# A change to a kernel

A Trainium2 kernel in Tile. Each change is traced through the code before it is run; then its result is given, and at the end why.

## The inputs

From the reference program:

~~~python
D_MODEL = 1024
BATCH = 1
SEQ = 256
DEPTH = 2
N_HEADS = 8
N_KV_HEADS = 2
HEAD_DIM = 64
Q_PER_KV = N_HEADS // N_KV_HEADS
ATTN_WIDTH = N_HEADS * HEAD_DIM
KV_WIDTH = N_KV_HEADS * HEAD_DIM
N_BRANCH = 3
CMP_LEN = 32
CMP_STRIDE = 16
CMP_HIDDEN = 128
SEL_LEN = 64
SEL_TOPK = 16
N_LOCAL_SEL = 2
WINDOW = 512
Q_BLOCK = 64
CONV_WIDTH = D_MODEL // 2
CONV_KERNEL = 31
MIX_WIDTH = ATTN_WIDTH + CONV_WIDTH
IN_WIDTH = ATTN_WIDTH + 6 * KV_WIDTH + N_HEADS * N_BRANCH + 2 * CONV_WIDTH
ROPE_THETA = 500000.0
ROPE_DIM = HEAD_DIM // 4
D_FF = 7 * D_MODEL // 2
N_EXPERTS = 8
TOP_K = 2
MOE_BLOCK = 128
EPS = 1e-6
GRID_W = 64
CTX_LEN = 256
N_MIXERS = 4
ROPE_THETA_2 = 10000.0
NEG_INF = -1e30
Q_BLOCK_2 = 128
D_FF_2 = -(-(8 * D_MODEL) // (3 * 256)) * 256
SWA_HEADS = D_MODEL // HEAD_DIM
SWA_KV_HEADS = 4
SWA_WINDOW = 128
NA_HEADS = D_MODEL // HEAD_DIM
NA_KH = 8
NA_KW = 16
NA_QCB = 16
NA_SLAB = 2 * NA_KW
POOL_WINDOWS = (2, 4, 8, 16)
POOL_GROUPS = len(POOL_WINDOWS)
def setup_inputs(seed=0):
    out = dict(first_inputs(seed))
    for name, value in second_inputs(seed + 1).items():
        if name != "x":
            out[name + "_2"] = value
    return out
def setup_inputs(seed=0):
    import zlib
    import numpy as np
    out = dict(_drawn_inputs(seed))
    spreads = {}
    factors = {'q_norm_g': 5.591,
     'k_norm_g': 4.055,
     'cmp_pos_k': 7.355,
     'conv_ln_b': 3.106,
     'b_ada_2': 6.117,
     'g_mix_2': 8.0,
     'g_ffn_2': 3.683,
     'swa_g_q_2': 8.0,
     'swa_g_k_2': 8.0,
     'swa_sink_2': 8.0,
     'na_g_q_2': 8.0,
     'na_g_k_2': 8.0,
     'na_rpb_2': 8.0}
    for name, (base, spread) in spreads.items():
        noise = np.random.default_rng([zlib.crc32(name.encode()), seed]).standard_normal(out[name].shape)
        drawn = base * np.exp(spread * noise) if base else spread * noise
        out[name] = jnp.asarray(drawn.astype(out[name].dtype))
    for name, factor in factors.items():
        out[name] = (out[name] * factor).astype(out[name].dtype)
    return out
~~~

## The kernel

This version passes the check below. Parts that the changes do not touch are left out, as marked.

~~~python
from contextlib import ExitStack
import math
import numpy as np
import concourse.bass as bass
import concourse.tile as tile
from concourse import mybir
F32 = mybir.dt.float32
F32R = mybir.dt.float32r
BF16 = mybir.dt.bfloat16
I32 = mybir.dt.int32
AF = mybir.ActivationFunctionType
OP = mybir.AluOpType
AX = mybir.AxisListType
PSUM = bass.MemoryType.PSUM
D = 1024
S = 256
HD = 64
# ... lines 18 to 23 left out
def _const_array():
    parts = []
    pos = 0
    def add(name, a):
        nonlocal pos
        a = np.asarray(a, np.float32).reshape(128, -1)
        CONST_COLS[name] = (pos, pos + a.shape[1])
        pos += a.shape[1]
        parts.append(a)
# ... lines 33 to 53 left out
    for t in range(2):
        tok = t * 128 + p
        for a, ps in enumerate((tok // 64, tok % 64)):
# ... lines 57 to 70 left out
def bc(ap, shape):
    return ap.to_broadcast(shape)
class Net:
# ... lines 74 to 81 left out
        P = lambda name, **kw: ctx.enter_context(tc.tile_pool(name=name, **kw))
# ... lines 83 to 88 left out
    def acc(self, name="acc"):
        return self.ps.tile([128, 512], F32, tag="acc", bufs=4, name=name)
    def mm(self, name="mm", dt=F32):
        return self.ps.tile([128, 512], dt, tag="mm", bufs=4, name=name)
    def load(self, src, pool=None, bufs=0):
# ... lines 94 to 97 left out
        raw = (pool or self.wp).tile([128, 4, 512], F32, tag="raw", bufs=bufs or self.nraw, name="raw")
        k, n = src.shape[0] // 128, src.shape[1]
        self.nc.sync.dma_start(raw[:, :k, :n], src.rearrange("(k p) n -> p k n", p=128))
        return raw
    def slab(self, src, nk, n, name="w"):
        nc = self.nc
        res = []
        for k0 in range(0, nk, 4):
            kk = min(4, nk - k0)
            raw = self.loaded.pop(0) if self.loaded else self.load(src[k0 * 128:(k0 + kk) * 128, :])
            for i in range(0, kk, 2):
                hi = self.wp.tile([128, 2, 512], F32R, tag="whi", bufs=self.nhi, name=name + "_hi")
                lo = self.wp.tile([128, 2, 512], F32R, tag="wlo", bufs=self.nhi, name=name + "_lo")
                nc.scalar.activation(hi[:, :, :n], raw[:, i:i + 2, :n], AF.Copy)
                nc.vector.tensor_tensor(lo[:, :, :n], raw[:, i:i + 2, :n], hi[:, :, :n].bitcast(F32), op=OP.subtract)
                for k in range(2):
                    res.append((hi[:, k, :n], lo[:, k, :n]))
        return res
    def slab256(self, src, name="w"):
        nc = self.nc
        raw = self.wp.tile([128, 4, 512], F32, tag="raw", bufs=self.nraw, name=name + "_raw")
# ... lines 119 to 121 left out
        for i in range(2):
            hl = [self.wp.tile([128, 2, 512], F32R, tag=tag, bufs=self.nhi, name=name + tag) for tag in ("whi", "wlo")]
            self.split(hl[0], hl[1], raw[:, 2 * i:2 * i + 2])
            hi, lo = (y.rearrange("p a (b n) -> p (a b) n", b=2) for y in hl)
# ... lines 126 to 128 left out
        mm = self.nc.tensor.matmul
        mm(out, lh, rh, start=start, stop=False, **kw)
        mm(out, ll, rh, start=False, stop=False, **kw)
        mm(out, lh, rl, start=False, stop=stop, **kw)
# ... lines 133 to 154 left out
    def setup2(self, z):
# ... lines 156 to 159 left out
        for i, nm in enumerate(("above", "below", "tri")):
# ... lines 161 to 255 left out
    def rstd_of(self, ss, shape, n, eng, name="rstd"):
        r = self.small.tile(shape, F32, tag=f"rstd{shape[-1]}", name=name)
        v = self.small.tile(shape, F32, tag=f"var{shape[-1]}", name="var")
        eng.tensor_scalar(v, ss, 1.0 / n, EPS, op0=OP.mult, op1=OP.add)
        self.rsqrt(r, v, *(self.small.tile(shape, F32, tag=f"rs{i}{shape[-1]}", name="rst") for i in "tu"), eng)
        return r
    def rsqrt(self, r, v, t, u, e):
        e.tensor_scalar(r.bitcast(I32), v.bitcast(I32), -0.5, float(0x5F3759DF), op0=OP.mult, op1=OP.add)
        e.tensor_tensor(t, r, r, op=OP.mult)
        e.tensor_tensor(t, t, v, op=OP.mult)
        if e is self.nc.vector:
            e.scalar_tensor_tensor(u, t, -10.0 / 3.0, t, op0=OP.add, op1=OP.mult)
            e.scalar_tensor_tensor(r, u, 5.0, r, op0=OP.add, op1=OP.mult)
            e.scalar_tensor_tensor(t, r, -27.0 / 1024.0, r, op0=OP.mult, op1=OP.mult)
            e.tensor_tensor(t, t, v, op=OP.mult)
            e.scalar_tensor_tensor(r, t, 0.5625, r, op0=OP.add, op1=OP.mult)
        else:
            e.tensor_scalar(u, t, 0.375, -1.25, op0=OP.mult, op1=OP.add)
            e.tensor_tensor(u, u, t, op=OP.mult)
            e.tensor_scalar(u, u, 1.875, None, op0=OP.add)
            e.tensor_tensor(r, r, u, op=OP.mult)
            e.tensor_tensor(t, r, r, op=OP.mult)
            e.tensor_tensor(t, t, v, op=OP.mult)
            e.tensor_scalar(t, t, -0.5, 1.5, op0=OP.mult, op1=OP.add)
            e.tensor_tensor(r, t, r, op=OP.mult)
    def row_rstd(self, x, pool):
        nc = self.nc
        sq = pool.tile([128, D], F32, tag="s4", bufs=3, name="sqj")
        ss = self.small.tile([128, 1], F32, name="ss")
        nc.scalar.activation(sq, x, AF.Square, accum_out=ss)
        return self.rstd_of(ss, [128, 1], D, nc.vector)
    def norm_T(self, xh, xl, srcs, pool=None, tag="xs", bufs=4, tags=None):
        nc = self.nc
        with ExitStack() as es:
            pool = pool or es.enter_context(self.tc.tile_pool(name="norm", bufs=1))
            for h, t0, a, b in srcs:
                xs = [pool.tile([128, D], F32, tag=tags[t] if tags else tag, bufs=1 if tags else bufs, name="xs")
                      for t in range(2)]
                for t in range(2):
                    ss = self.small.tile([128, 1], F32, tag="ss", name="ss")
                    nc.scalar.activation(xs[t], h[:, t], AF.Square, accum_out=ss)
                    r = self.rstd_of(ss, [128, 1], D, nc.vector)
                    nc.vector.tensor_scalar(xs[t], h[:, t], r, None, op0=OP.mult)
                for k in range(0, 8, 2):
                    pt = self.mm("xt")
                    for i in range(2):
                        for t in range(2):
                            o = 256 * i + 128 * t
                            nc.tensor.transpose(pt[:, o:o + 128], xs[t][:, (k + i) * 128:(k + i + 1) * 128], self.ident)
                    dst = [z[:, k:k + 2, t0 * 128:t0 * 128 + 256] for z in (xh, xl)]
                    p2 = pt.rearrange("p (i t) -> p i t", i=2)
                    if b is None:
                        for i in range(2):
                            nc.scalar.activation(dst[0][:, i], p2[:, i], AF.Copy, scale=a[:, k + i:k + i + 1])
                            nc.vector.scalar_tensor_tensor(dst[1][:, i], p2[:, i], a[:, k + i:k + i + 1],
                                                           dst[0][:, i].bitcast(F32), op0=OP.mult, op1=OP.subtract)
# ... lines 312 to 318 stand in the diff
                            nc.vector.tensor_scalar(v[:, i], p2[:, i], a[:, k + i:k + i + 1], b[:, k + i:k + i + 1],
                                                    op0=OP.mult, op1=OP.add)
                    self.split(dst[0], dst[1], v)
    def mcol(self, i, who, part):
        o = 48 * who + 8 * part
        return self.mcols[:, i, o:o + 8]
    def to_T(self, hi, lo, src, t, T=None):
        nc = self.nc
        for h in range(2):
            pt = self.mm("xt")
            for k in range(4):
                nc.tensor.transpose(pt[:, k * 128:(k + 1) * 128], src[:, (4 * h + k) * 128:(4 * h + k + 1) * 128],
                                    self.ident)
            v = pt.rearrange("p (k t) -> p k t", k=4)
            self.split(hi[:, 4 * h:4 * h + 4, t * 128:(t + 1) * 128], lo[:, 4 * h:4 * h + 4, t * 128:(t + 1) * 128], v)
    def brow(self, pool, src, n, tag, bufs=1, eng=None):
        t = pool.tile([128, n], F32, tag=tag, bufs=bufs, name=tag)
        (eng or self.nc.gpsimd).dma_start(t, bass.AP(tensor=src.tensor, offset=src.offset, ap=[[0, 128], [1, n]]))
        return t
    def head_rms(self, pool, v, gains, tag="hsq", bufs=1, eng="PP"):
        nc = self.nc
        H = v.shape[1]
        sq = pool.tile([128, H, HD], F32, tag=tag, bufs=bufs, name="hsq")
        nc.scalar.activation(sq, v, AF.Square)
        ss = self.small.tile([128, H], F32, tag=f"hss{H}", name="hss")
        nc.vector.tensor_reduce(ss, sq, axis=AX.X, op=OP.add)
        r = self.rstd_of(ss, [128, H], HD, self.eng)
        e = [nc.vector if c == "V" else nc.gpsimd for c in eng]
        e[0].tensor_tensor(v, v, bc(r[:, :, None], [128, H, HD]), op=OP.mult)
        for h0, h1, g in gains:
            e[1].tensor_tensor(v[:, h0:h1], v[:, h0:h1], bc(g[:, None, :], [128, h1 - h0, HD]), op=OP.mult)
    def sigmoid_(self, out, x):
        nc = self.nc
        nc.scalar.activation(out, x, AF.Tanh, scale=0.5)
        nc.vector.tensor_scalar(out, out, 0.5, 0.5, op0=OP.mult, op1=OP.add)
    def mixer1(self, l):
        nc, a, tc = self.nc, self.a, self.tc
        P = 128
        x = self.x
        with ExitStack() as es:
            pool = es.enter_context(tc.tile_pool(name=f"mix{l}", bufs=1))
            if l == 0:
                g_row = self.brow(pool, a["attn_norm_g"][l], D, "s4", 3, nc.sync)
            xh = pool.tile([P, 8, S], F32R, tag="xh", name="xh")
            xl = pool.tile([P, 8, S], F32R, tag="xl", name="xl")
            w_in = a["w_in"][l]
            if l:
                self.norm_T(xh, xl, [(x, 0, self.col[("attn_norm_g", 1)], None)], pool, "s4", 3)
            for t in range(2 - 2 * l):
                r = self.row_rstd(x[:, t], pool)
                xs = pool.tile([P, D], F32, tag="s4", bufs=3, name="xs")
                nc.vector.scalar_tensor_tensor(xs, x[:, t], r, g_row, op0=OP.mult, op1=OP.mult)
                self.to_T(xh, xl, xs, t)
# ... lines 372 to 376 left out
            w0 = self.slab(w_in[:, 512:1024], 8, 512, "wkv")
            for t, pt in enumerate(self.proj_tok(w0, xh, xl, range(2), 512)):
# ... lines 379 to 385 left out
            w0 = self.slab(w_in[:, 1024:1304], 8, 280, "wkw")
            for t, pt in enumerate(self.proj_tok(w0, xh, xl, range(2), 280)):
# ... lines 388 to 390 left out
            w0 = self.slab(w_in[:, 0:512], 8, 512, "wq")
            for t, pt in enumerate(self.proj_tok(w0, xh, xl, range(2), 512)):
                nc.scalar.activation(pr[:, t, 0:8].rearrange("p h d -> p (h d)"), pt, AF.Copy)
            fill = self.conv(l, pool, xh, xl, mc)
            def steps(i):
                for _ in range(self.pre[i]):
# ... lines 397 to 401 left out
            for t in range(2):
                self.head_rms(pool, pr[:, t], [(0, 8, qg), (8, 10, kg[:, 64:128]), (10, 12, kg[:, 128:192])], "s4", 3)
                self.rope16(pool, pr[:, t], self.rope1[:, 0, t], self.rope1[:, 1, t], P)
                hl = pool.tile([P, 8, 2, HD], F32R, tag="s4", bufs=3, name="hl")
                self.split(hl[:, :, 0], hl[:, :, 1], pr[:, t, 0:8])
                for g in range(2):
                    pt = self.mm("qt", F32R)
                    for h in range(4):
                        nc.tensor.transpose(pt[:, h * P:(h + 1) * P], hl[:, 4 * g + h].rearrange("p a d -> p (a d)"),
# ... lines 411 to 426 left out
            mah, mal = (pool.tile([P, 4, S], F32R, name="ma" + i) for i in "hl")
            pc = self.compressed(pool, qT, kcT, gt)
            def pair(c):
# ... lines 430 to 432 left out
                def pv(heads):
                    po = self.mm("po")[:, :S]
                    q = slice(32 * c, 32 * c + 32)
# ... lines 436 to 439 left out
                    for j in range(2):
                        o = slice(64 * j, 64 * j + 64)
# ... lines 442 to 448 left out
            f = [(h[:, k], l[:, k]) for h, l in m for k in range(h.shape[1])]
            for n, t, b in self.last_tok(lambda o: self.slab(a["w_out"][l][:, o], 8, 512, "wo"), f, (0, 1)):
# ... lines 451 to 453 left out
        P = 128
# ... lines 455 to 482 left out
    def mm3w(self, out, wh, wl, xh, xl, start, stop, **kw):
        mm = self.nc.tensor.matmul
        mm(out, wh, xh, start=start, stop=False, **kw)
        mm(out, wh, xl, start=False, stop=False, **kw)
        mm(out, wl, xh, start=False, stop=stop, **kw)
# ... lines 488 to 490 left out
    def rope16(self, pool, v, cos, sin, np_):
        nc = self.nc
        H = v.shape[1]
# ... lines 494 to 504 left out
    def attn1_head(self, pool, h, kv, qT, kT, gt):
        nc = self.nc
        P = 128
# ... lines 508 to 511 left out
        for t in range(2):
            w = P * (t + 1)
            sc = self.acc("sc").rearrange("p (b k) -> p b k", b=2)
            nc.tensor.matmul(sc[:, :, :w], qT[:, h, t * P:(t + 1) * P], kT[:, kv, 0, :, :w], start=True, stop=False)
            for b in range(2):
                nc.tensor.matmul(sc[:, b, t * P:(t + 1) * P], self.identb, self.aboveb, start=False, stop=False,
                                 skip_group_check=True)
            nc.tensor.matmul(sc[:, :, :w], qT[:, h, t * P:(t + 1) * P], kT[:, kv, 1, :, :w], start=False, stop=True)
            nc.vector.tensor_reduce(mx[:, t], sc[:, :, :w], axis=AX.X, op=OP.max)
            scs.append(sc)
        nc.vector.tensor_scalar(mx, mx, -0.125, None, op0=OP.mult)
        o = (slice(0, P), slice(P, 384))
# ... lines 524 to 534 left out
        P = 128
# ... lines 536 to 544 left out
    def compress(self, l, pool, cv, kg):
        nc, a = self.nc, self.a
        P = 128
# ... lines 548 to 564 left out
        for i, nm in enumerate(("k", "v")):
# ... lines 566 to 575 left out
        part = pool.tile([P, 256], F32, tag="sg", bufs=1, name="hidp")
# ... lines 577 to 581 left out
        for i, nm in enumerate("kvv"):
# ... lines 583 to 631 left out
        P = 128
# ... lines 633 to 641 left out
        for g in range(8):
            for q in range(4):
                nc.tensor.matmul(pt[32 * q:32 * q + 32, :S], ws[:, 8 * q + g, :], rep[:, q, 4 * g:4 * g + S],
                                 start=g == 0, stop=g == 7, tile_position=(0, 32 * q))
        nc.scalar.activation(y[:, j], pt[:, :S], AF.Identity, bias=self.col[("conv_b", l)][:, j:j + 1])
    def conv(self, l, pool, xh, xl, parts):
        nc = self.nc
        P = 128
        w_in = self.a["w_in"][l]
        hp = pool.tile([P, 4, 288], F32, name="hpad")
        nc.gpsimd.memset(hp[:, :, :30], 0.0)
        nc.gpsimd.memset(hp[:, :, 286:], 0.0)
        y = pool.tile([P, 4, S], F32, tag="pr", name="cy")
        for j in range(4):
            if j % 2 == 0:
                wa, wg = (self.slab256(w_in[:, o + 128 * j:o + 128 * j + 256], "wu") for o in (1304, 1816))
            pt = self.acc("glu")
            for o, w in ((0, wa), (256, wg)):
                for k in range(8):
                    js = slice(j % 2 * P, j % 2 * P + P)
                    self.mm3w(pt[:, o:o + S], w[k][0][:, js], w[k][1][:, js], xh[:, k, :], xl[:, k, :], k == 0, k == 7)
            sg = pool.tile([P, S], F32, tag="sg", bufs=1, name="sg")
            nc.scalar.activation(sg, pt[:, 256:512], AF.Tanh, scale=0.5)
            nc.vector.scalar_tensor_tensor(hp[:, j, 30:286], sg, 1.0, pt[:, 0:256], op0=OP.add, op1=OP.mult)
            yield
            if j:
                self.conv_taps(l, pool, hp, y, j - 1)
                yield
        self.conv_taps(l, pool, hp, y, 3)
        yield
        pm = self.mm("cmean")
        for j in range(4):
            nc.tensor.matmul(pm[:, :S], self.mean512, y[:, j], start=j == 0, stop=j == 3)
        nc.vector.tensor_tensor(y, y, bc(pm[:, None, :S], [P, 4, S]), op=OP.subtract)
        sq = pool.tile([P, 4, S], F32, tag="s4", bufs=3, name="csq")
        nc.scalar.activation(sq, y, AF.Square)
        pv = self.mm("cvar")
        for j in range(4):
            nc.tensor.matmul(pv[:, :S], self.mean512, sq[:, j], start=j == 0, stop=j == 3)
        rs = pool.tile([P, 4, S], F32, tag="s4", bufs=3, name="crs")
        nc.vector.tensor_scalar(rs[:, 1], pv[:, :S], EPS, None, op0=OP.add)
        self.rsqrt(rs[:, 0], rs[:, 1], rs[:, 2], rs[:, 3], nc.vector)
        rs = rs[:, 0]
        nc.vector.tensor_tensor(y, y, bc(rs[:, None, :], [P, 4, S]), op=OP.mult)
        for j in range(4):
            nc.vector.tensor_scalar(y[:, j], y[:, j], self.col[("conv_ln_g", l)][:, j:j + 1],
                                    self.col[("conv_ln_b", l)][:, j:j + 1], op0=OP.mult, op1=OP.add)
        nc.scalar.activation(sq, y, AF.Tanh, scale=0.5)
        nc.vector.tensor_scalar(sq, sq, 0.5, 0.5, op0=OP.mult, op1=OP.add)
        nc.vector.tensor_tensor(y, y, sq, op=OP.mult)
# ... lines 692 to 718 stand in the diff
        P = 128
        x = self.x
        with tc.tile_pool(name="ffn1", bufs=1) as pool:
            xh = pool.tile([P, 8, S], F32R, name="xh")
            xl = pool.tile([P, 8, S], F32R, name="xl")
            yield self.asteps[0]
            self.norm_T(xh, xl, [(x, 0, self.col[("ffn_norm_g", 0)], None)], pool, "s4", 3)
            wg, wu, wd = a["ffn_w_gate"][0], a["ffn_w_up"][0], a["ffn_w_down"][0]
            acc = [[self.acc(f"y{t}{n}") for n in range(2)] for t in range(2)]
            ns = DFF // 512
            def down(s, hh, hl):
                for n in range(2):
                    w = self.slab(wd[s * 512:(s + 1) * 512, n * 512:(n + 1) * 512], 4, 512, "wd")
                    yield 0
                    for t in range(2):
                        for k in range(4):
                            self.mm3(acc[t][n], hh[:, k, t * P:(t + 1) * P], hl[:, k, t * P:(t + 1) * P], w[k][0],
                                     w[k][1], s == 0 and k == 0, s == ns - 1 and k == 3)
            prev = None
            for s in range(ns):
                hh = pool.tile([P, 4, S], F32R, tag="hh", bufs=2, name="hh")
                hl = pool.tile([P, 4, S], F32R, tag="hl", bufs=2, name="hl")
                c = slice(s * 512, (s + 1) * 512)
                sg = self.slab(wg[:, c], 8, 512, "wg")
                yield self.asteps[1][s]
                su = self.slab(wu[:, c], 8, 512, "wu")
                yield 0
                self.ffn_in(xh, xl, sg, su, S, hh, hl, pool)
                if prev:
                    yield from down(*prev)
                prev = (s, hh, hl)
            yield from down(*prev)
            for t in range(2):
                for n in range(2):
                    xs = x[:, t, n * 512:(n + 1) * 512]
                    nc.vector.tensor_tensor(xs, acc[t][n], xs, op=OP.add)
    def moe(self, tok, prep):
        nc, a, tc = self.nc, self.a, self.tc
        P = 128
        x = self.x
        wg, wu, wd = a["moe_w_gate"][0], a["moe_w_up"][0], a["moe_w_down"][0]
        with tc.tile_pool(name="moe", bufs=1) as pool:
            raws = [(w[0], h, c) for c in (0, 512) for w in (wg, wu) for h in (0, 512)]
            raws += [(wd[0], 0, 0), (wd[0], 0, 512), (wg[0], 0, 1024), (wg[0], 512, 1024)]
            def ahead(n):
                for _ in range(n):
                    w, h, c = raws.pop(0)
                    loaded.append(self.load(w[h:h + 512, c:c + 512]))
            loaded = []
            self.more, self.turn = pool, -1
# ... lines 769 to 774 left out
            with tc.tile_pool(name="route", bufs=1) as rp:
                xh = rp.tile([P, 8, S], F32R, name="xh")
                xl = rp.tile([P, 8, S], F32R, name="xl")
                for h in range(2):
                    for t in range(2):
# ... lines 780 to 782 left out
                        o = slice(t * P, (t + 1) * P)
                        self.split(xh[:, 4 * h:4 * h + 4, o], xl[:, 4 * h:4 * h + 4, o], pt.rearrange("p (k t) -> p k t", k=4))
                rs = []
                for t in range(2):
# ... lines 787 to 789 left out
                    rs.append(self.rstd_of(ss, [P, 1], D, nc.vector))
                self.route(rp, xh, xl, rs, gate, pos, cnt)
# ... lines 792 to 796 left out
            w0 = self.slab(wg[0][:, :512], 8, 512, "wg")
# ... lines 798 to 803 left out
            with tc.tile_pool(name="experts", bufs=1) as ep:
                self.experts(pool, ep, th, tl, pos, gate, oh, xe, w0, prep)
            self.more = None
    def overflow(self, th, tl, pos, gate, cnt):
        nc, a, tc = self.nc, self.a, self.tc
        P = 128
        x = self.x
        wg, wu, wd = a["moe_w_gate"][0], a["moe_w_up"][0], a["moe_w_down"][0]
        ns = DFF // 512
        most = nc.values_load(cnt[0:1, 0:1], min_val=0, max_val=S)
        with tc.If(most > P):
            with tc.tile_pool(name="over", bufs=1) as pool:
                no = pool.tile([P, 1], F32, name="no")
                nc.vector.memset(no, -1.0)
                with tc.For_i(0, NE, 1) as e:
# ... lines 819 to 823 left out
                    for i, z in enumerate((pos, gate)):
# ... lines 825 to 837 left out
                    for k in range(8):
                        pt = self.mm("xe")[:, :P]
                        for n, (z, t) in enumerate(((th, 0), (th, 1), (tl, 0), (tl, 1))):
# ... lines 841 to 844 left out
                    y = [self.acc("oy") for _ in range(2)]
                    dyn = lambda w, r, c: w[bass.ds(e, 1), r, c].rearrange("o k n -> (o k) n")
                    def weights(src):
                        raw = self.load(src, pool, 1)
                        for k in range(4):
                            wh, wl = (pool.tile([P, 512], F32R, name="ow" + y) for y in "hl")
                            self.split(wh, wl, raw[:, k])
                            yield wh, wl
                    for s in range(ns):
                        c = slice(s * 512, (s + 1) * 512)
                        h = pool.tile([P, 512], F32, name="oh_")
                        for w_, first in ((wg, True), (wu, False)):
                            pt = self.mm("gu")
                            for k0 in range(0, 8, 4):
                                for k, w in enumerate(weights(dyn(w_, slice(k0 * P, (k0 + 4) * P), c)), k0):
                                    self.mm3(pt, eh[:, k], el[:, k], *w, k == 0, k == 7)
                            if first:
                                nc.scalar.activation(h, pt, AF.Silu)
                            else:
                                nc.vector.tensor_tensor(h, h, pt, op=OP.mult)
                        hh = pool.tile([P, 4, P], F32R, tag="ohh", name="ohh")
                        hl = pool.tile([P, 4, P], F32R, tag="ohl", name="ohl")
# ... lines 867 to 869 left out
                        self.split(hh, hl, pt.rearrange("p (j t) -> p j t", j=4))
                        for n in range(2):
                            for k, w in enumerate(weights(dyn(wd, c, slice(n * 512, (n + 1) * 512)))):
                                self.mm3(y[n], hh[:, k], hl[:, k], *w, s == 0 and k == 0,
                                         s == ns - 1 and k == 3)
                    yh, yl = (pool.tile([P, 4, P], F32R, tag=y, name=y).rearrange("p j t -> p (j t)") for y in ("ohh", "ohl"))
                    for n in range(2):
                        o = slice(n * 512, (n + 1) * 512)
# ... lines 878 to 884 left out
    def route(self, rp, xh, xl, rs, gate, pos, cnt):
        nc, a = self.nc, self.a
        P = 128
        pl = self.mm("lgT")
        for k in range(8):
            for i, z in enumerate((xh, xl)):
# ... lines 891 to 905 left out
        nc.vector.tensor_tensor(m64(eq), m64(eq), bc(self.c["before"][:, None, :], [P, 2, 64]), op=OP.mult)
# ... lines 907 to 934 left out
    def gather(self, pool, th, tl, pos, e):
        nc = self.nc
        P = 128
# ... lines 938 to 943 left out
        for k in range(0, 8, 2):
            pt = self.mm("xe")
            for i in range(2):
                o = slice(i * 256, (i + 1) * 256)
                for n, (z, t) in enumerate(((th, 0), (th, 1), (tl, 0), (tl, 1))):
# ... lines 949 to 954 left out
    def experts(self, xpool, pool, th, tl, pos, gate, oh, xe, w0, prep):
        nc, a = self.nc, self.a
        P = 128
        x = self.x
        wg, wu, wd = a["moe_w_gate"][0], a["moe_w_up"][0], a["moe_w_down"][0]
# ... lines 960 to 969 left out
        def proj(w, e):
            pt = self.mm("gu")
# ... lines 972 to 975 left out
        def turn(s, h):
            hh = pool.tile([P, 4, P], F32R, tag="hh", bufs=2, name="hh")
            hl = pool.tile([P, 4, P], F32R, tag="hl", bufs=2, name="hl")
# ... lines 979 to 981 left out
            self.split(hh, hl, pt.rearrange("p (j t) -> p j t", j=4))
            return hh, hl
        def down(e, s, hT):
            if s == 0:
                ya[e] = [self.acc("y0"), self.acc("y1")]
            hh, hl = hT
            for n in range(2):
                w = self.slab(wd[e][s * 512:(s + 1) * 512, n * 512:(n + 1) * 512], 4, 512, "wd")
                for k in range(4):
                    self.mm3(ya[e][n], hh[:, k, :], hl[:, k, :], w[k][0], w[k][1], s == 0 and k == 0,
                             s == ns - 1 and k == 3)
        def combine(e):
            yh = pool.tile([P, D], F32R, tag="yh", bufs=1, name="yh")
            yl = pool.tile([P, D], F32R, tag="yl", bufs=1, name="yl")
            for n in range(2):
                o = slice(n * 512, (n + 1) * 512)
                self.split(yh[:, o], yl[:, o], ya[e][n])
            for n in range(2):
                o = slice(n * 512, (n + 1) * 512)
# ... lines 1001 to 1007 left out
        for e in range(NE):
# ... lines 1009 to 1012 left out
            for s in range(ns):
                c = slice(s * 512, (s + 1) * 512)
                pg = proj(w0 or self.slab(wg[e][:, c], 8, 512, "wg"), e)
                w0 = None
                h = pool.tile([P, 512], F32, tag="h", bufs=2, name="h")
                nc.scalar.activation(h, pg, AF.Silu)
# ... lines 1019 to 1022 left out
                pu = proj(self.slab(wu[e][:, c], 8, 512, "wu"), e)
# ... lines 1024 to 1032 left out
    def ada_setup(self):
# ... lines 1034 to 1036 left out
        sg = const.tile([128, 16], F32, name="condsg")
        i0 = self.col["c"]
        both = self.cols[:, self.col_at["c"]:self.col_at["c"] + 16]
        self.sigmoid_(sg, both)
        nc.vector.tensor_tensor(self.cond[:, :, 0:2].rearrange("p k i -> p i k"),
                                both.rearrange("p (i k) -> p i k", i=2), sg.rearrange("p (i k) -> p i k", i=2),
# ... lines 1043 to 1095 left out
    def mod_row(self, pool, i, who, part, tag, bufs):
        return self.brow(pool, self.mod[i, who, part * D:(part + 1) * D], D, tag, bufs)
    def proj_tok(self, w, xh, xl, tiles, n):
        bk = [self.acc("pj") for _ in tiles]
        for k in range(len(w)):
            for b, t in zip(bk, tiles):
                self.mm3(b[:, :n], xh[:, k, t * 128:(t + 1) * 128], xl[:, k, t * 128:(t + 1) * 128], w[k][0], w[k][1],
                         k == 0, k == len(w) - 1)
        return bk
    def parts(self, pool, y, i):
        h, l = (pool.tile(y.shape, F32R, name=f"part{i}{c}") for c in "hl")
        for k in range(y.shape[1]):
            self.split(h[:, k], l[:, k], y[:, k])
        return h, l
    def last_tok(self, weights, f, tiles):
        for n in range(2):
            o = slice(n * 512, (n + 1) * 512)
            w = weights(o)
            for ts in (tiles,) if n == 0 else [(t,) for t in tiles]:
                bk = [self.acc("pj") for _ in ts]
                for k in range(len(w)):
                    for b, t in zip(bk, ts):
                        z = slice(t * 128, (t + 1) * 128)
                        self.mm3(b, f[k][0][:, z], f[k][1][:, z], w[k][0], w[k][1], k == 0, k == len(w) - 1)
                for b, t in zip(bk, ts):
                    yield o, t, b
    def proj256(self, w, xs, order, dst):
        for n in order:
            b = self.acc("pj")
            xh, xl = xs[n]
            for t in range(2):
                if t or n != order[0]:
                    yield
                o = slice(t * 128, (t + 1) * 128)
                for k in range(8):
                    self.mm3(b[:, 256 * t:256 * t + 256], xh[:, k, o], xl[:, k, o], w[k][0], w[k][1], k == 0, k == 7)
# ... lines 1132 to 1147 left out
    def all(gen):
        for _ in gen:
            pass
    @staticmethod
    def pipeline(units, fill, steps, lead=0):
        last, n = None, 0
        for _ in range(lead):
            next(fill, None)
        u = next(units)
        while u:
            probs, pv = u
            p = probs()
            for _ in range(steps[n % len(steps)]):
# ... lines 1161 to 1167 left out
    def heads_pv(self, pool, out, v, p, chunks, perm, first, last):
        P = 128
        for i in range(0, chunks, 2):
            z = []
            for j in range(2):
# ... lines 1173 to 1176 left out
                z.append(pool.tile([P, 512], F32, tag="pT", bufs=self.npT, name="pT"))
                self.copy_pT(z[-1], pt)
            for k in range(2):
                self.pair(out, [v(i + k, j) for j in range(2)], [y[:, 256 * k:256 * k + 256] for y in z], first and i + k == 0,
# ... lines 1181 to 1183 left out
    def swa(self, hc, xc):
        nc, a, tc = self.nc, self.a, self.tc
        P = 128
        x = self.x
        with ExitStack() as es:
            pool = es.enter_context(tc.tile_pool(name="swa", bufs=1))
            xs = [[pool.tile([P, 8, 256], F32R, tag=z + "l", name=z) for z in ("xh", "xl")], xc]
            self.norm_T(*xs[0], [(x, 0, self.mcol(0, 0, 1), self.mcol(0, 0, 0))])
# ... lines 1192 to 1225 left out
            def units():
                for g in range(4):
                    while g not in q:
                        next(fill)
                    if g % 2 == 0:
                        m.append(main.tile([P, 4, 512], F32, tag="xhl" if g else "m", name="m"))
# ... lines 1232 to 1245 left out
            def pair(g, c, kT, qr):
# ... lines 1247 to 1255 left out
                for ctx in range(2):
                    def probs(ctx=ctx):
                        return [self.swa_probs(pool, 4 * g + 2 * c + j, ctx, qT[:, j], kT, sink, nsink) for j in range(2)]
                    def pv(p, ctx=ctx):
                        if not ctx:
                            po.append(self.mm("po"))
# ... lines 1262 to 1267 left out
            def both():
                more, n = self.ada(main, 1), 0
                for _ in queries():
# ... lines 1271 to 1282 left out
            m = [self.parts(pool, y, i) for i, y in enumerate(m)]
            gl = self.mod_row(pool, 0, 0, 2, "gl", 1)
            gc = self.mod_row(pool, 0, 1, 2, "gc", 1)
            f = [(h[:, k], l[:, k]) for h, l in m for k in range(h.shape[1])]
            for n, t, b in self.last_tok(lambda o: self.slab(a["swa_w_o_2"][0][:, o], 8, 512, "wo"), f, (2, 3, 0, 1)):
                self.gated_add(pool, (x, hc)[t // 2][:, t % 2, n], b, (gl, gc)[t // 2][:, n])
# ... lines 1289 to 1293 left out
    def swa_probs(self, pool, hg, ctx, q, kT, sink, nsink):
        nc = self.nc
        P = 128
        mx, sm, es = (self.small.tile([P, 2], F32, tag=f"a{i}", name=i) for i in ("mx", "sm", "es"))
        sc, p = [], []
        for t in range(2):
            if not (ctx and t):
                bank, pb = self.acc("sc"), pool.tile([P, 512], F32, tag="p", bufs=self.np, name="p")
            o = slice(256 * t, 256 * t + 256) if ctx else slice(0, 512)
            s = bank[:, o]
            p.append(pb[:, o])
            qt = q[:, (2 * ctx + t) * P:(2 * ctx + t + 1) * P]
            nc.tensor.matmul(s, qt, kT[:, 0, 256 * ctx:], start=True, stop=False)
            if not ctx:
                nc.tensor.matmul(s[:, 128 - 128 * t:256 - 128 * t], self.identb, (self.aboveb, self.belowb)[t], start=False,
                                 stop=False, skip_group_check=True)
# ... lines 1310 to 1312 left out
            sc.append(s)
        if ctx:
            nc.vector.tensor_reduce(mx, bank.rearrange("p (t k) -> p t k", t=2), axis=AX.X, op=OP.max)
# ... lines 1316 to 1324 left out
    def na(self, hc):
        nc, a, tc = self.nc, self.a, self.tc
        P = 128
        x = self.x
        with ExitStack() as es:
            pool = es.enter_context(tc.tile_pool(name="na", bufs=1))
            xs = [[pool.tile([P, 8, 256], F32R, tag=z + "lc"[who], name=z) for z in ("xh", "xl")] for who in range(2)]
            for who, h in ((1, hc), (0, x)):
                self.norm_T(*xs[who], [(h, 0, self.mcol(1, who, 1), self.mcol(1, who, 0))])
# ... lines 1334 to 1346 left out
            def projections():
# ... lines 1348 to 1356 left out
                for g in range(1, 4):
                    kr, qr, vr = (main.tile([P, n, 4, HD], F32, tag=nm, bufs=2, name=nm)
                                  for nm, n in (("kr", 4), ("qr", 2), ("vr", 4)))
                    for z, y, gain in ((1, kr, gk), (0, qr, gq)):
                        n = y.shape[1]
# ... lines 1362 to 1369 left out
            def units():
                for g in range(4):
                    while g not in qkv:
                        next(fill)
                    if g % 2 == 0:
                        m.append(main.tile([P, 4, 256], F32, tag="xhl" if g else "m", name="m"))
# ... lines 1376 to 1401 left out
                self.split(kl[:, :, :, 0], kl[:, :, :, 1], kr[:, :, 2 * c:2 * c + 2])
                for h in range(2):
                    pt = self.mm("kt", F32R)
                    for t in range(4):
                        nc.tensor.transpose(pt[:, t * P:(t + 1) * P], kl[:, t, h].rearrange("p a d -> p (a d)"), self.identr)
                    nc.scalar.copy(kT[:, h], pt.bitcast(F32))
                def probs():
                    return [self.na_probs(pool, qT[:, h], kT[:, h], nb[:, h]) for h in range(2)]
                def pv(p):
                    po = self.mm("po")[:, :256]
                    self.heads_pv(pool, po, lambda k, h: vr[:, k, 2 * c + h],
                                  [lambda t, k, y=y: y[t][:, P * k:P * k + P] for y in p], 4, self.c["flip"], True, True)
                    nc.vector.tensor_copy(m[g // 2][:, 2 * (g % 2) + c, :], po)
                return probs, pv
            fill = projections()
            self.pipeline(units(), fill, self.nsteps, self.nlead)
            es2.close()
            pool = es.enter_context(tc.tile_pool(name="na_o", bufs=1))
            m = [self.parts(pool, y, i) for i, y in enumerate(m)]
            gl = self.mod_row(pool, 1, 0, 2, "gl", 1)
            f = [(h[:, k], l[:, k]) for h, l in m for k in range(h.shape[1])]
            for n, t, b in self.last_tok(lambda o: self.slab(a["na_w_o_2"][0][:, o], 8, 512, "wo"), f, (0, 1)):
                self.gated_add(pool, x[:, t, n], b, gl[:, n])
    def na_probs(self, pool, q, kT, nb):
        nc = self.nc
        P = 128
        mx, sm = (self.small.tile([P, 2], F32, tag=f"a{i}", name=i) for i in ("mx", "sm"))
        sc, p = [], []
        for t in range(2):
            s = self.acc("sc")
            p.append(pool.tile([P, 512], F32, tag="p", bufs=self.np, name="p"))
            for i in range(2):
                nc.tensor.matmul(s, q[:, i, t * P:(t + 1) * P], kT, start=i == 0, stop=i == 1)
            nc.vector.tensor_tensor(s[:, :256], s[:, :256], nb[:, 2 - 2 * t:6 - 2 * t].rearrange("p m k -> p (m k)"), op=OP.add)
            nc.vector.tensor_reduce(mx[:, t:t + 1], s, axis=AX.X, op=OP.max)
            sc.append(s)
        nc.vector.tensor_scalar(mx, mx, -1.0, None, op0=OP.mult)
        for t in range(2):
            nc.scalar.activation(p[t], sc[t], AF.Exp, bias=mx[:, t:t + 1], accum_out=sm[:, t:t + 1])
        nc.vector.reciprocal(sm, sm)
        for t in range(2):
            nc.vector.tensor_scalar(p[t], p[t], sm[:, t:t + 1], None, op0=OP.mult)
        return p
    def ffn2(self, i, hc):
        nc, a, tc = self.nc, self.a, self.tc
        P = 128
        T = 512 if hc is not None else 256
        nt = T // P
        x = self.x
        with ExitStack() as es:
# ... lines 1452 to 1461 stand in the diff
            cuts = [(c, min(512, DFF2 - c)) for c in range(0, DFF2, 512)]
            last = len(cuts) - 1
            def down(s, c, n, hh, hl):
                for o in (slice(0, 512), slice(512, 1024)):
                    w = self.slab(wd[c:c + n, o], n // P, 512, "wd")
                    yield 1
                    for t, b in enumerate(self.proj_tok(w, hh, hl, range(nt), 512)):
                        if s == 0:
                            nc.vector.tensor_copy(y[:, t, o], b)
                        else:
                            nc.vector.tensor_tensor(y[:, t, o], b, y[:, t, o], op=OP.add)
            todo = [(t, slice(o, o + 512)) for o in (0, 512) for t in range(nt)]
            def gated(s, n):
                for t, o in [todo.pop(0) for _ in range(n) if s == last and todo]:
                    self.gated_add(pool, res(t, o), y[:, t, o], g[t // 2][:, o])
            prev = []
# ... lines 1478 to 1490 stand in the diff
                if 0 < s < last:
                    yield from down(*prev.pop(0))
            f = [(hh[:, k], hl[:, k]) for _, _, n, hh, hl in prev for k in range(n // P)]
            c = prev[0][1]
            for o, t, b in self.last_tok(lambda o: self.slab(wd[c:, o], (DFF2 - c) // P, 512, "wd"), f,
                                         (2, 3, 0, 1) if nt > 2 else (0, 1)):
                self.gated_add(pool, res(t, o), b, g[t // 2][:, o])
                if i == 1:
                    nc.sync.dma_start(self.out[0, t * P:(t + 1) * P, o], x[:, t, o])
    @staticmethod
    def weave(main, filler):
        for n in main:
            for _ in range(n):
                next(filler, None)
# ... lines 1505 to 1510 stand in the diff
    pre, msteps = (0, 6, 0), (1, 1, 1, 1)
    nsteps = (7, 6, 6, 6, 6, 6, 0, 0)
    lead, nlead = 8, 12
    def run(self, stage=99, first=1):
        nc, a = self.nc, self.a
        self.nraw, self.nhi = 3, 5
        self.setup()
        if first > 1:
            with self.tc.tile_pool(name="setup", bufs=1) as pool:
                self.setup2(pool.tile([128, 1152], F32, name="setup"))
        for st in range(first, 9):
            if st > stage or st in (4, 5) and st != first:
                continue
            self.eng = nc.gpsimd if st in self.POOL else nc.vector
            if st == 1:
                self.weave(self.mixer1(0), iter(()))
            elif st == 2:
                with self.tc.tile_pool(name="ada0", bufs=1) as pool:
                    self.weave(self.ffn1(), self.ada(pool, 0, 4))
            elif st == 3 or st == first == 4:
                if st == 3:
                    self.weave(self.mixer1(1), iter(()))
                if stage > 3:
                    self.hc = self.ctx.enter_context(self.tc.tile_pool(name="ctxp", bufs=1)).tile([128, 2, D], F32, name="hc")
                    with self.tc.tile_pool(name="tokens", bufs=1) as tok:
                        xc = []
                        def prep(pool):
                            if not pool:
                                nc.sync.dma_start(self.hc, a["ctx_2"][0].rearrange("(t p) d -> p t d", p=128))
                                return
                            xc.extend(tok.tile([128, 8, 256], F32R, tag=z, bufs=1, name="ctx" + z) for z in ("th", "tl"))
                            self.norm_T(*xc, [(self.hc, 0, self.mcol(0, 1, 1), self.mcol(0, 1, 0))], pool, tags=("yh", "yl"))
                        self.moe(tok, prep if stage > 4 else None)
                        if stage > 4:
                            self.swa(self.hc, xc)
            elif st == 6:
                with self.tc.tile_pool(name="ada1", bufs=1) as pool:
                    self.weave(self.ffn2(0, self.hc), iter(()))
            elif st == 7:
                self.na(self.hc)
            elif st == 8:
                self.weave(self.ffn2(1, None), iter(()))
        if stage >= 8:
            return
        ov = self.out[0].rearrange("(t p) d -> p t d", p=128)
        for t in range(2):
            nc.sync.dma_start(ov[:, t], self.x[:, t])
def body(tc, args, out, stage=99, first=1):
    with ExitStack() as ctx:
        Net(tc, ctx, args, out).run(stage, first)
_INS = ["x", "positions", "attn_norm_g", "ffn_norm_g", "w_in", "w_out", "q_norm_g", "k_norm_g", "cmp_pos_k", "cmp_w1_k",
        "cmp_w2_k", "cmp_pos_v", "cmp_w1_v", "cmp_w2_v", "conv_w", "conv_b", "conv_ln_g", "conv_ln_b", "ffn_w_gate",
        "ffn_w_up", "ffn_w_down", "moe_router", "moe_w_gate", "moe_w_up", "moe_w_down", "c_2", "ctx_2", "c_ctx_2",
        "w_ada_2", "b_ada_2", "g_mix_2", "g_ffn_2", "w_gate_up_2", "w_down_2", "swa_w_qkv_2", "swa_g_q_2",
        "swa_g_k_2", "swa_sink_2", "swa_w_o_2", "na_w_qkv_2", "na_g_q_2", "na_g_k_2", "na_rpb_2", "na_w_o_2"]
def kernel(**inputs):
# ... lines 1567 to 1570 left out
    for name in _INS + ["consts"]:
        v = np.ascontiguousarray(CONSTS if name == "consts" else inputs[name])
        arrays[f"in_{name}_dram"] = v
        args[name] = nc.dram_tensor(f"in_{name}_dram", v.shape, mybir.dt.from_np(v.dtype), kind="ExternalInput").ap()
# ... lines 1575 to 1579 left out
~~~

## The check

Each version is built for the chip and then run in the instruction-level simulator with its race detector on. The run must end, and the outputs must be finite and agree with the reference within bounds. A version can fail by a data race, a semaphore race, a deadlock, NaN or inf, wrong values, a read of memory that it has not written, or a refusal by the build. The simulator fills memory that was never written with NaN and refuses most reads of bytes that still belong to an earlier tile. Tile gives a tile its slot at its first write; tiles of one tag take their slots in the order in which the code first writes them, while other ready work may be reordered; a deadlock over slots is found when the kernel is built.

## Change 1, to the kernel above

~~~diff
--- before.py
+++ after.py
@@ -312,7 +312,7 @@
                         continue
                     v = pool.tile([128, 2, 256], F32, tag="v", bufs=2, name="v")
                     for i in range(2):
-                        if k % 4 == 0:
+                        if k in self.onact:
                             nc.scalar.activation(v[:, i], p2[:, i], AF.Identity, scale=a[:, k + i:k + i + 1],
                                                  bias=b[:, k + i:k + i + 1])
                         else:
@@ -692,27 +692,30 @@
         mh, ml = (pool.tile([P, 4, S], F32R, tag=tag, name="mc" + tag) for tag in ("xh", "xl"))
         self.split(mh, ml, y)
         parts.append((mh, ml))
-    def ffn_in(self, xh, xl, wg, wu, T, hh, hl, pool, cut=False):
-        nc = self.nc
-        P = 128
-        nj = wg[0][0].shape[-1] // P
+    def ffn_banks(self, T, n):
+        per = 512 // T
+        return [b[:, i * T:(i + 1) * T] for b in [self.mm("gu") for _ in range(0, n, per)] for i in range(per)]
+    def ffn_gu(self, bk, w, xh, xl, T, o, first):
+        for k in range(8):
+            for j, b in enumerate(bk):
+                js = slice(j * 128, (j + 1) * 128)
+                self.mm3w(b[:, o], w[k][0][:, js], w[k][1][:, js], xh[:, k, o], xl[:, k, o],
+                          first and k == 0 and j % (512 // T) == 0, k == 7, skip_group_check=True)
+    def ffn_in(self, xh, xl, wg, wu, T, hh, hl, pool, bk=None):
+        nc = self.nc
+        nj = wg[0][0].shape[-1] // 128
         si = []
         for w in (wg, wu):
-            per = 512 // T
-            bk = [b[:, i * T:(i + 1) * T] for b in [self.mm("gu") for _ in range(0, nj, per)] for i in range(per)]
-            for o in (slice(256, 512), slice(0, 256)) if cut and w is wg else (slice(0, T),):
-                for k in range(8):
-                    for j in range(nj):
-                        js = slice(j * P, (j + 1) * P)
-                        self.mm3w(bk[j][:, o], w[k][0][:, js], w[k][1][:, js], xh[:, k, o], xl[:, k, o],
-                                  k == 0 and j % per == 0 and not (cut and w is wg and o.start == 0), k == 7,
-                                  skip_group_check=True)
+            o = slice(0, 256 if bk else T)
+            b = bk or self.ffn_banks(T, nj)
+            self.ffn_gu(b, w, xh, xl, T, o, not bk)
+            bk = None
             for j in range(nj):
                 if w is wg:
-                    si.append(pool.tile([P, T], F32, tag="silu", bufs=4, name="silu"))
-                    nc.scalar.activation(si[j], bk[j], AF.Silu)
+                    si.append(pool.tile([128, T], F32, tag="silu", bufs=4, name="silu"))
+                    nc.scalar.activation(si[j], b[j], AF.Silu)
                 else:
-                    nc.vector.tensor_tensor(si[j], si[j], bk[j], op=OP.mult)
+                    nc.vector.tensor_tensor(si[j], si[j], b[j], op=OP.mult)
                     self.split(hh[:, j, :T], hl[:, j, :T], si[j])
     def ffn1(self):
         nc, a, tc = self.nc, self.a, self.tc
@@ -1452,10 +1455,17 @@
             pool = es.enter_context(tc.tile_pool(name=f"ffn2{i}x", bufs=1))
             xh = pool.tile([P, 8, T], F32R, name="xh")
             xl = pool.tile([P, 8, T], F32R, name="xl")
-            self.norm_T(xh, xl, [(h, 2 * who, self.mcol(i, who, 4), self.mcol(i, who, 3)) for who, h in ((1, hc), (0, x))
-                                 if h is not None])
+            wgu, wd = a["w_gate_up_2"][i], a["w_down_2"][i]
+            sg = bk = None
+            for who, h in ((1, hc), (0, x)):
+                if h is None:
+                    continue
+                self.norm_T(xh, xl, [(h, 2 * who, self.mcol(i, who, 4), self.mcol(i, who, 3))])
+                if who:
+                    sg = self.slab(wgu[:, :512], 8, 512, "wg")
+                    bk = self.ffn_banks(T, 4)
+                    self.ffn_gu(bk, sg, xh, xl, T, slice(256, 512), True)
             pool = es.enter_context(tc.tile_pool(name=f"ffn2{i}", bufs=1))
-            wgu, wd = a["w_gate_up_2"][i], a["w_down_2"][i]
             g = [self.brow(pool, self.mod[i, who, 5 * D:6 * D], D, f"g{who}", 1, nc.sync) for who in range(nt // 2)]
             y = pool.tile([P, nt, D], F32, name="y")
             res = lambda t, o: (x, hc)[t // 2][:, t % 2, o]
@@ -1478,13 +1488,13 @@
             for s, (c, n) in enumerate(cuts):
                 hh = pool.tile([P, 4, T], F32R, tag="hh", bufs=2, name="hh")
                 hl = pool.tile([P, 4, T], F32R, tag="hl", bufs=2, name="hl")
-                sg = self.slab(wgu[:, c:c + n], 8, n, "wg")
+                sg = s == 0 and sg or self.slab(wgu[:, c:c + n], 8, n, "wg")
                 yield 1
                 gated(s, 3)
                 su = self.slab(wgu[:, DFF2 + c:DFF2 + c + n], 8, n, "wu")
                 yield 1
                 gated(s, 3)
-                self.ffn_in(xh, xl, sg, su, T, hh, hl, pool, s == 0 and nt > 2)
+                self.ffn_in(xh, xl, sg, su, T, hh, hl, pool, bk if s == 0 else None)
                 yield 1
                 gated(s, 2)
                 prev.append((s, c, n, hh, hl))
@@ -1505,6 +1515,7 @@
         for _ in filler:
             pass
     POOL = (1, 3)
+    onact = (0, 2, 4, 6)
     asteps = 1, (2, 2, 2, 2, 2, 2, 0)
     nextra = 6
     steps, ratio = (3, 2, 2, 2, 3, 2, 2, 2, 2, 2, 2, 1, 1, 1, 1, 1), 0.6
~~~

### Trace

1. Hunks in order.
- Hunk 1 (`norm_T`): `k % 4 == 0` becomes `k in self.onact`. It selects the engine that reads PSUM `p2` (tag "mm") and writes `v`.
- Hunk 2: `ffn_in` is split into `ffn_banks` (allocates tag "mm" tiles), `ffn_gu` (matmuls) and `ffn_in` with an optional `bk`. It touches the start flags and the column slice `o`.
- Hunk 3 (`ffn2`): one `norm_T` call becomes two, context first. Between them come `slab` (tags "raw", "whi", "wlo"), `ffn_banks(T, 4)` and `ffn_gu` on columns 256:512. `wgu, wd` move up.
- Hunk 4: trip `s == 0` reuses `sg` and passes `bk`.
- Hunk 5: `onact = (0, 2, 4, 6)`.

2. Hunks 1 and 5. The loop is `for k in range(0, 8, 2)`, so k = 0, 2, 4, 6, all in `onact`. Every `v[:, i]` now comes from `nc.scalar.activation(..., AF.Identity, scale=a[...], bias=b[...])`, which is `p2*a + b`, equal up to rounding to the VectorE branch with `op0=OP.mult, op1=OP.add`. The source is fp32 PSUM, the target fp32 SBUF, and the scale and bias are [128,1] columns, all legal for ScalarE. `onact` is a class attribute, defined before use. Only the balance of engines changes.

3. Hunk 2 with `bk=None` (`ffn1`, `ffn2(1, None)`, and trips s > 0). `o = slice(0, T)`, `first = True`, and the start flag is `k == 0 and j % (512 // T) == 0`. For T = 256, per = 2, so j = 0 and j = 2 start, and j = 1 and j = 3 share those banks on columns 256:512. The Trainium skill, page "PSUM — Partial Sum Buffer", states that a first matmul clears the written-bits of the whole bank, and that a later group on disjoint columns then overwrites where the bits are clear. The flags match that idiom. The last cut has DFF2 = 2816, so c = 2560, n = 256, nj = 2: one bank for T = 256 and two for T = 512. `range(0, n, per)` gives those counts. These paths issue the old instruction sequence.

4. Hunk 4, expression `s == 0 and sg or self.slab(...)`. For i = 1, `hc` is None, `sg` stays None, and the slab is loaded; `bk` is None. For i = 0 and s = 0 the non-empty list `sg` is reused. For s = 1 to 5 the first operand is False and a fresh slab is loaded. The first cut is (0, 512), which agrees with `wgu[:, :512]`.

5. Values for i = 0, T = 512, per = 1. `ffn_banks(512, 4)` returns four whole "mm" tiles. The context `norm_T` has t0 = 2 and writes `xh[:, k:k+2, 256:512]`; `ffn_gu` then reads `xh[:, k, 256:512]`, already written. Each bank gets start at k = 0. Later `ffn_in` runs `o = slice(0, 256)` with `first = not bk = False`, so these matmuls overwrite where the bits were cleared by the earlier start. `bk = None` follows, and the `wu` trip takes fresh banks over 0:512. The arithmetic holds provided the four tiles keep their banks in between.

6. Can the four `bk` tiles keep their banks while the second `norm_T` runs? The tag is defined by `self.ps.tile([128, 512], dt, tag="mm", bufs=4, name=name)`. `self.mm("gu")` and `self.mm("xt")` differ only in name, so both draw on the same 4 slots. The order of first writes in `ffn2(0, hc)` is:
- context `norm_T`: `pt` for k = 0, 2, 4, 6, four tiles, each released after its two activations read it;
- `ffn_gu` at k = 0: j = 0, 1, 2, 3 first write the four `bk` tiles, which take all 4 slots;
- second `norm_T` (who = 0): `pt = self.mm("xt")` at k = 0, first written by `nc.tensor.transpose(pt[:, o:o + 128], ...)`, needs a fifth slot.

7. When does a `bk` slot come free? The last access of `bk[j]` is `nc.scalar.activation(si[j], b[j], AF.Silu)` in `ffn_in`. It reads all 512 columns, so it follows the matmuls on columns 0:256. Those read `xh[:, k, 0:256]` and `xl[:, k, 0:256]`. Those columns are written by `self.split(dst[0], dst[1], v)` in the second `norm_T` with t0 = 0, and `v` is made from `p2`, a view of the `pt` that has no slot. The chain closes on itself: `pt` needs a slot, the slot needs the Silu, the Silu needs the matmuls on 0:256, the matmuls need `xh[:, 0:2, 0:256]`, and those need `pt`.

8. Could reordering break the chain? Tiles of one tag are first written in code order, so the four `bk` first writes precede the transpose into `pt`. The second `norm_T` cannot run its transposes ahead of them. No `bk` tile has a shorter life, since j = 0 to 3 all need the k = 0 matmul on columns 0:256. The old code finished both norms before it allocated any "gu" bank, which is why 4 slots sufficed. Stage 6 calls `self.ffn2(0, self.hc)` with `hc` set, so this path is built. The cycle is present on every schedule.

9. Weight slots. The early `slab(..., 8, 512)` makes 4 "whi" and 4 "wlo" tiles with `bufs=self.nhi`, set to 5 in `run`. They stay live until the matmuls on 0:256. The second `norm_T` uses neither tag, so they add nothing to the chain of step 7. `su` takes the fifth slot and its other tiles follow the release of `sg`, whose last reads do not depend on `su`. Any later change of `nhi`, and the state of `self.loaded`, lie in omitted lines.

10. Space. The "norm" pool is now opened twice in turn with the same tags ("xs" 4 × 4 KiB, "v" 2 × 2 KiB), and the slab uses existing tags of `wp`. SBUF does not grow. PSUM remains 4 "acc" plus 4 "mm" slots, which is the 8 banks, so no spare bank exists for `pt`. `wgu` is now defined before its first use in hunk 3.

11. Weighing. Hunks 1, 2, 4 and 5 keep values and operands legal. Hunk 3 holds all four "mm" slots across a `norm_T` that needs an "mm" slot to produce the input of the matmuls that free them. This fault is certain and does not depend on data. A deadlock over slots is found when the kernel is built, so it comes before any simulated access. The forecast is a deadlock in stage 6, at the first transpose of the second `norm_T` in `ffn2(0, hc)`.

Verdict before the run: it deadlocks (chance of passing: 3 in 100).

### Result

The version deadlocked.

~~~text
DeadlockException: Deadlock detected!
Tile wu_hi_19432 (needed by I-19434, InstActivation from kernel.py::111) is waiting for a slot of tag 'whi' of pool 'weights' (bufs=5); all of that tag's slots are held by wg_hi_19220, wg_hi_19224, wg_hi_19230, wg_hi_19234, wu_hi_19428.
Tile raw_19674 (needed by I-19675, InstDMACopy from kernel.py::100) is waiting for a slot of tag 'raw' (without tag= or offset=, a tile's tag is its name) of pool 'weights' (bufs=3); all of that tag's slots are held by raw_19426, raw_19436, raw_19664.
Tile xt_19375 (needed by I-19376, InstMatmult from kernel.py::304) is waiting for a slot of tag 'mm' of pool 'psum' (bufs=4); all of that tag's slots are held by gu_19238, gu_19239, gu_19240, gu_19241.
If the tiles on a line above must be live at the same time, raise bufs= for their tag or give some of them another tag.
  line 1587, in kernel: with tile.TileContext(nc) as tc:
~~~

## Trying a fix

Steps 6 and 7 found this fault: xt_19375 waits for tag 'mm' while gu_19238 to gu_19241 hold bufs=4. The whi and raw lines are followers. The early banks need slots that norm_T never uses; tag "acc" has four, next needed only by `down`.

~~~diff
--- before.py
+++ after.py
@@ -1464,5 +1464,5 @@
                 if who:
                     sg = self.slab(wgu[:, :512], 8, 512, "wg")
-                    bk = self.ffn_banks(T, 4)
+                    bk = [self.acc("gu") for _ in range(4)]
                     self.ffn_gu(bk, sg, xh, xl, T, slice(256, 512), True)
             pool = es.enter_context(tc.tile_pool(name=f"ffn2{i}", bufs=1))
~~~

With T = 512 each early bank is one whole "acc" tile, so shapes and start flags stay. All four "mm" slots remain for the second norm_T. The "acc" slots come free at the Silu reads of trip 0, before `proj_tok` in `down` asks for four at trip 1. The whi wait then ends when the matmuls on columns 0:256 release sg. No tile is added. The remaining risk is in omitted lines or in a fault that the deadlock hid. Chance of passing: 90 in 100.

The patched version passed the check.

The run confirms that moving the four early banks to tag "acc" ends the deadlock and that the outputs pass; the patched version was not run on a chip. The patch cures the fault and keeps all of the change but the tag of those banks, the early context matmuls included. What it gives up is "acc" slots: all four are held until the Silu reads of trip 0. `onact` was not tested alone.

## Why change 1 failed

The rule comes from the code and the message: tiles live together cannot outnumber `bufs` of their tag, and a tile that is needed to release the holders must not wait behind them. Before the change both norms ran before any "gu" bank was taken, so "mm" was free for every `pt`.

On a chip. The build stops while the instructions are being ordered, so no program exists and nothing reaches a chip.

The trace in hindsight. The forecast was right, and steps 6 to 8 decided it. Step 9 left open a later change of `nhi`; the message bears out the value 5 and the count made there. Step 2 took the form of the column operands from `self.mcols`, and step 3 took DFF2 = 2816 from the reference's `D_FF_2`; the kernel's definitions of both are left out, and neither bears on the fault. The trace named no second fault, and the patched version showed none.

To carry over. When a change keeps tiles of a tag live across another stage, as an accumulation started early does with its PSUM tiles, count the tiles of that tag held at that point against `bufs`. Then check whether the stage in between takes a tile of the same tag to produce what the held tiles still need before their release.
